# A change to a kernel

A Trainium2 kernel in Tile for eight cores. Each change is traced through the code before it is run; then its result is given, and at the end why.

## The inputs

From the reference program:

~~~python
D_MODEL = 1024
BATCH = 1
SEQ = 512
DEPTH = 2
N_META = 16
BLOCK = 128
WINDOW = 128
ATT_HEADS = 8
ATT_KV_HEADS = 2
HEAD_DIM = 64
SSM_HEADS = 16
SSM_HEAD_DIM = 64
SSM_INNER = SSM_HEADS * SSM_HEAD_DIM
SSM_GROUPS = 2
SSM_STATE = 64
SSM_CONV = 4
CONF_DIM = D_MODEL
CONF_KERNEL = 31
D_FF = 4 * D_MODEL
EPS = 1e-6
LN_EPS = 1e-5
Q_W = ATT_HEADS * HEAD_DIM
KV_W = ATT_KV_HEADS * HEAD_DIM
BC_W = SSM_GROUPS * SSM_STATE
XBC_W = SSM_INNER + 2 * BC_W
S_Q = Q_W
S_K = S_Q + KV_W
S_V = S_K + KV_W
S_Z = S_V + SSM_INNER
S_XBC = S_Z + XBC_W
IN_W = S_XBC + SSM_HEADS
MIX_W = Q_W + SSM_INNER
N_EVEN = (DEPTH + 1) // 2
N_ODD = DEPTH // 2
FRONT_PAD = BLOCK - N_META
kernel_name = "hybrid_swa_ssd_conformer_trunk"
~~~

The reference program's inputs, by name, type and shape, before any split over the cores:

~~~text
x: bfloat16 [1, 512, 1024]
meta_tokens: bfloat16 [16, 1024]
mix_norm_even: bfloat16 [1, 1024]
w_in: bfloat16 [1, 1024, 3088]
ssm_conv_w: bfloat16 [1, 4, 1280]
ssm_conv_b: bfloat16 [1, 1280]
dt_bias: bfloat16 [1, 16]
a_log: bfloat16 [1, 16]
d_skip: bfloat16 [1, 16]
ssm_norm_w: bfloat16 [1, 1024]
q_norm: bfloat16 [1, 64]
k_norm: bfloat16 [1, 64]
sinks: bfloat16 [1, 8]
w_out: bfloat16 [1, 1536, 1024]
mix_norm_odd: bfloat16 [1, 1024]
pw1_w: bfloat16 [1, 1024, 2048]
pw1_b: bfloat16 [1, 2048]
dw_w: bfloat16 [1, 31, 1024]
dw_b: bfloat16 [1, 1024]
ln_g: bfloat16 [1, 1024]
ln_b: bfloat16 [1, 1024]
pw2_w: bfloat16 [1, 1024, 1024]
pw2_b: bfloat16 [1, 1024]
mlp_norm: bfloat16 [2, 1024]
w_up: bfloat16 [2, 1024, 4096]
w_down: bfloat16 [2, 4096, 1024]
~~~

## The kernel

This version passes the check below. Parts that the changes do not touch are left out, as marked.

~~~python
import numpy as np
import ml_dtypes
import concourse.bass as bass
from concourse import mybir
BF = mybir.dt.bfloat16
F32 = mybir.dt.float32
AF = mybir.ActivationFunctionType
OP = mybir.AluOpType
AX = mybir.AxisListType
EPS = 1e-6
LN_EPS = 1e-5
NEG = -1e30
ALL = ("core_a", "core_b", "hbm")
G8 = [list(range(8))]
def input_shard_spec():
    return {
        "dt_bias": (None, ALL),
        "a_log": (None, ALL),
        "d_skip": (None, ALL),
        "sinks": (None, ALL),
        "ssm_norm_w": (None, ALL),
        "w_out": (None, None, ALL),
# ... lines 23 to 33 left out
C_ID, C_TRI, C_SEL, C_DIST = 0, 128, 256, 512
D_M1, D_CUR, D_PREV, D_M2, D_M0 = 0, 17, 145, 273, 290
D_TC, D_TP, D_TM = 435, 563, 691
D_END = 963
C_END = C_DIST + D_END
BIG = 1e30
def _consts():
# ... lines 41 to 64 left out
    c[:, C_DIST:C_END] = d
    return c.astype(ml_dtypes.bfloat16)
R_CWX, R_CWB, R_CBX, R_CBB, R_SN, R_QK, R_GO, R_GM = 0, 4, 8, 9, 10, 11, 12, 13
R_BA, R_BG, R_DWB, R_LNG, R_LNB, R_P2B, R_DW = 15, 16, 17, 18, 19, 20, 21
DBG = False
class Half:
    pass
def kernel(tc, ins, outs):
    nc = tc.nc
    out = outs[0]
    V, S, T, P, D = nc.vector, nc.scalar, nc.tensor, nc.gpsimd, nc.sync
# ... lines 76 to 81 left out
    def grp(pid):
        return pid // 4
    from contextlib import ExitStack
    with ExitStack() as es:
        W = es.enter_context(tc.sbuf_pool(name="wts", bufs=1))
        K = es.enter_context(tc.sbuf_pool(name="keep", bufs=1))
        X = es.enter_context(tc.sbuf_pool(name="tmp", bufs=2))
        RX = es.enter_context(tc.sbuf_pool(name="rx", bufs=3))
        PM = es.enter_context(tc.psum_pool(name="pm", bufs=3))
        PY = es.enter_context(tc.psum_pool(name="py", bufs=1))
        PA = es.enter_context(tc.psum_pool(name="pa", bufs=2))
        PS = es.enter_context(tc.psum_pool(name="ps", bufs=2))
        def dbg(name, ap, shape, dt):
            if DBG:
                t = nc.dram_tensor("dbg_" + name, list(shape), dt)
                nc.sync.dma_start(out=t[tuple(slice(None) for _ in shape)], in_=ap)
        def after(later, earlier, sync=False):
            cls = mybir.DependencyClass.Sync if sync else mybir.DependencyClass.NoSync
            tc.add_manual_dep(later.ins, earlier.ins.name, mybir.DependencyInfo(cls, mybir.DependencyReason.DATA), reason="order")
        xt = K.tile([80, 1024], BF, name="xt", tag="EB")
# ... lines 102 to 105 left out
        ct = W.tile([128, C_END], BF, name="ct")
        S.dma_start(out=ct[:, 0:256], in_=ctab[:, 0:256])
        gT = K.tile([128, 8], BF, name="gT")
        S.dma_start(out=gT[:], in_=ins["mix_norm_even"][0].rearrange("(k p) -> p k", p=128))
        dw_in = K.tile([31, 128], BF, name="dw_in")
        S.dma_start(out=dw_in[:], in_=ins["dw_w"][0])
        ident = ct[:, C_ID:C_ID + 128]
        tri = ct[:, C_TRI:C_TRI + 128]
        cg = W.tile([128, 2, 128], BF, name="cg")
        ones, blk64 = cg[:, 0, :], cg[:, 1, :]
        V.memset(ones, 1.0)
        e01 = W.tile([128, 2, 2], BF, name="e01")
# ... lines 118 to 120 left out
        sel2 = W.tile([16, 2, 128], F32, name="sel2")
# ... lines 122 to 124 left out
        ec = K.tile([128, 4], F32, name="ec")
# ... lines 126 to 128 left out
        def power(o, i, scale, p, bias=None):
            S.activation(o, i, AF.Ln, scale=scale, bias=ec[0:i.shape[0], 0:1] if bias is None else bias)
            return S.activation(o, o, AF.Exp, scale=p)
        zw = K.tile([128, 512], BF, name="zw")
        V.memset(zw[:], 0.0)
        def warm(n, behind=None, cols=512):
            wps = PA.tile([128, 512], F32, name="at", tag="at")
            for i in range(n):
                m = T.matmul(wps[:, 0:cols], lhsT=zw[:, 0:128], rhs=zw[:, 0:cols], start=True, stop=True)
                if i == 0 and behind is not None:
                    after(m, behind)
        beats = []
        def beat(f):
            def g(*a, **k):
                m = f(*a, **k)
                beats.append(m)
                return m
            return g
        def fill(n, cols=256):
            for m in beats:
                warm(n, m, cols)
            beats.clear()
        warm(12)
        win = W.tile([128, 8, 578], BF, name="win", tag="win")
        wi = ins["w_in"][0].rearrange("(k p) c -> p k c", p=128)
        g_s = grp(pid_s)
        offs = [(0, 768 + pid_s * 128, 128), (128, 1792 + pid_s * 128, 128), (256, 2816 + g_s * 64, 64),
                (320, 2944 + g_s * 64, 64), (384, pid_s * 64, 64), (448, 512 + g_s * 64, 64),
                (512, 640 + g_s * 64, 64), (576, 3072 + pid_s * 2, 2)]
        def load_win(idx, gate=None):
            for o, src, w in [offs[i] for i in idx]:
                d = D.dma_start(out=win[:, :, o:o + w], in_=wi[:, :, bass.ds(src, w)])
                if gate is not None:
                    after(d, gate, sync=True)
            return d
        load_win((4, 5, 6, 7))
        junk = K.tile([80, 1024], BF, name="junk", tag="EA")
        ssx = K.tile([80, 4], F32, name="ssx")
        S.activation(junk[:, 0:560], xt[:, 0:560], AF.Square, accum_out=ssx[:, 0:1])
        V.scalar_tensor_tensor(junk[:, 560:], xt[:, 560:], 1.0, xt[:, 560:], OP.mult, OP.mult, accum_out=ssx[:, 1:2])
        V.tensor_scalar(ssx[:, 2:3], ssx[:, 1:2], 1.0 / 1024, EPS, OP.mult, OP.add)
        power(ssx[:, 3:4], ssx[:, 0:1], 1.0 / 1024, -0.5, bias=ssx[:, 2:3])
        dgx = K.tile([80, 2, 80], BF, name="dgx")
        V.tensor_scalar(dgx[:, 0, :], ident[0:80, 0:80], ssx[:, 3:4], None, OP.mult)
        V.scalar_tensor_tensor(dgx[:, 1, :], ident[0:80, 0:80], ssx[:, 3:4], dgx[:, 0, :], OP.mult, OP.subtract)
        up = [PM.tile([128, 4, 80], F32, name="up", tag="mm") for _ in range(2)]
        for k in range(8):
            for lo in range(2):
                m_up = T.matmul(up[k // 4][:, k % 4, :], lhsT=xt[:, k * 128:(k + 1) * 128], rhs=dgx[:, lo, :], start=lo == 0, stop=lo == 1)
        fl = [K.tile([128, 8, 32], BF, name=f"fl{i}") for i in range(2)]
        uT = [K.tile([128, 8, 272], BF, name="uTA", tag="partA"), K.tile([128, 8, 256], BF, name="uTB", tag="partB")]
        warm(8, m_up)
        def gain_k(j, n):
            return gT[:, 4 * j:4 * j + 4].unsqueeze(2).to_broadcast([128, 4, n])
        for i in range(2):
            for j in range(2):
                v_up = V.tensor_tensor(fl[i][:, 4 * j:4 * j + 4, :], up[j][:, :, 32 * i:32 * i + 32], gain_k(j, 32), OP.mult)
        for j in range(2):
            V.tensor_tensor(uT[0][:, 4 * j:4 * j + 4, 0:16], up[j][:, :, 64:80], gain_k(j, 16), OP.mult)
        turn = []
        def in_turn(trigger):
            if turn:
                after(trigger, turn[-1])
            turn.append(trigger)
        def ag(stream, dst, src, pattern="R p f -> S p R f", kind="repeat", rows=None):
            dsts = [dst] + ([rows[0]] if rows else [])
            with tc.collective(replica_groups=G8, shared_outs=dsts, sems=len(dsts), stream=stream) as cc:
                inc = cc.remote_dma_broadcast_einops(dst, src, remote_sem=cc.sems[0], **{kind: pattern})
                in_turn(cc.last_trigger)
                cc.wait_inc(cc.sems[0], inc, acquire=[dst], expected_ns=0)
                if rows:
                    inc = cc.remote_dma_broadcast_einops(rows[0], rows[1](), remote_sem=cc.sems[1], repeat="R p f -> S (R p) f")
                    in_turn(cc.last_trigger)
                    cc.wait_inc(cc.sems[1], inc, acquire=[rows[0]])
        H = []
# ... lines 204 to 217 left out
        prm = K.tile([64, 128], BF, name="prm")
        cw = ins["ssm_conv_w"][0]
        cb = ins["ssm_conv_b"]
        sp = K.tile([128, 8], BF, name="sp")
        tb = K.tile([128, 2], F32, name="tb")
# ... lines 223 to 225 left out
            (sp[:, 4:5], ins["sinks"][0:1, :].to_broadcast([128, 1])),
            (sp[:, 5:7], ins["d_skip"][0:1, :].to_broadcast([128, 2])),
            (prm[R_QK:R_QK + 1, 0:64], ins["q_norm"][:, :]),
            (prm[R_QK:R_QK + 1, 64:128], ins["k_norm"][:, :]),
            (prm[R_SN:R_SN + 1, :], ins["ssm_norm_w"][:, :]),
            (prm[R_GO:R_GO + 1, :], ins["mix_norm_odd"][:, :]),
            (prm[R_GM:R_GM + 2, :], ins["mlp_norm"][:, :]),
        ]:
            P.dma_start(out=o, in_=src)
        def bc_cols(t, n):
            return t[:, 1024:1280].rearrange("k (s g d) -> k g s d", s=2, g=2)[:, bass.ds(g_s, 1)]
        D.dma_start(out=prm[R_CWX:R_CWX + 4, :], in_=cw[:, bass.ds(pid_s * 128, 128)])
        D.dma_start(out=prm[R_CWB:R_CWB + 4, :].rearrange("k (s d) -> k s d", s=2), in_=bc_cols(cw, 4)[:, 0])
        D.dma_start(out=prm[R_CBX:R_CBX + 1, :], in_=cb[:, bass.ds(pid_s * 128, 128)])
        D.dma_start(out=prm[R_CBB:R_CBB + 1, :].rearrange("k (s d) -> k s d", s=2), in_=bc_cols(cb, 1)[:, 0])
        D.dma_start(out=tb[:], in_=ptab[bass.ds(pid_s, 1), :].to_broadcast([128, 2]))
        load_win((2, 3))
        load_win((1,), v_up)
        D.dma_start(out=ct[:, 256:], in_=ctab[:, 256:])
        z_load = load_win((0,), v_up)
        xr = K.tile([128, 4, 128], BF, name="xr")
        xm = K.tile([16, 128], BF, name="xm")
        prm_late = [
            (R_BA, 1, ins["pw1_b"][:, bass.ds(pid_s * 128, 128)]),
            (R_BG, 1, ins["pw1_b"][:, bass.ds(pid_s * 128 + 1024, 128)]),
            (R_DWB, 1, ins["dw_b"][:, :]), (R_LNG, 1, ins["ln_g"][:, :]), (R_LNB, 1, ins["ln_b"][:, :]),
            (R_P2B, 1, ins["pw2_b"][:, :]),
        ]
        prm2 = K.tile([6, 128], BF, name="prm2")
        woa = W.tile([64, 8, 128], BF, name="woa")
        wos = W.tile([128, 8, 128], BF, name="wos")
        wup = [W.tile([128, 8, 512], BF, name="wup0"), None]
        wdn = [W.tile([128, 4, 1024], BF, name=f"wdn{i}") for i in range(2)]
        wp1 = W.tile([128, 8, 256], BF, name="wp1")
        wp2 = W.tile([128, 8, 128], BF, name="wp2")
        p1 = ins["pw1_w"][0].rearrange("(k p) c -> p k c", p=128)
        def load_mlp(L, i):
            for j in range(4):
                L.append(D.dma_start(out=wup[i][:, 2 * j:2 * j + 2, :], in_=ins["w_up"][i, j * 256:j * 256 + 256, :].rearrange("(k p) f -> p k f", p=128)))
            for j in range(4):
                L.append(D.dma_start(out=wdn[i][:, j:j + 1, :], in_=ins["w_down"][i, j * 128:j * 128 + 128, :].rearrange("(m p) f -> p m f", p=128)))
        def late_loads():
            L = []
# ... lines 269 to 282 left out
            for j in range(2):
                k = slice(4 * j, 4 * j + 4)
                L.append(D.dma_start(out=wp2[:, k, :], in_=ins["pw2_w"][0].rearrange("(k p) d -> p k d", p=128)[:, k, :]))
            return L
        def paced(L, depth, gate=None):
            for i, d in enumerate(L):
                if i >= depth:
                    after(d, L[i - depth], sync=True)
                elif gate is not None:
                    after(d, gate, sync=True)
        spf = K.tile([128, 8], F32, name="spf")
        after(V.tensor_copy(spf[:, 0:4], sp[:, 0:4]), v_up)
        na = K.tile([128, 2], F32, name="na")
        S.activation(na[:], spf[:, 2:4], AF.Exp)
        V.tensor_scalar(na[:], na[:], -1.0, None, OP.mult)
        pp = PS.tile([128, 64], BF, name="pp", tag="sd")
        T.transpose(pp[:, 0:15], prm[0:15, :], ident[0:15, 0:15])
        pc = K.tile([128, 24], F32, name="pc")
        after(V.tensor_copy(pc[:, 0:15], pp[:, 0:15]), v_up)
        def col(r):
            return pc[:, r:r + 1]
        V.tensor_scalar(pc[0:64, R_QK:R_QK + 1], pc[0:64, R_QK:R_QK + 1], 0.125, None, OP.mult)
        cdx = K.tile([128, 9, 128], BF, name="cdx")
        for i in (4, 5, 6, 7, 0, 1, 2, 3):
            cdx_last = V.tensor_scalar(cdx[:, i, :], ident, col(R_CWX + i), None, OP.mult)
        after(V.tensor_copy(spf[:, 4:5], sp[:, 4:5]), v_up)
        after(V.tensor_tensor(cdx[:, 8, :].rearrange("p (h d) -> p h d", h=2), ident.rearrange("p (h d) -> p h d", h=2),
                              sp[:, 5:7].unsqueeze(2).to_broadcast([128, 2, 64]), OP.mult), v_up)
        bias = K.tile([128, D_END], BF, name="bias")
        neg = K.tile([128, 128], BF, name="neg")
        after(V.tensor_scalar(neg[:], tri, 1.0, -NEG, OP.subtract, OP.mult), v_up)
        def make_bias(kT_op):
            after(V.tensor_scalar(bias[:], ct[:, C_DIST:C_END], tb[:, 0:1], None, OP.mult), kT_op)
            for o in (D_M1, D_M2, D_M0):
                V.tensor_copy(bias[:, o + 16:o + 17], sp[:, 4:5])
            sk = K.tile([32, 1], F32, name="sk")
            V.tensor_tensor(sk[:], spf[0:32, 4:5], ident[0:32, 16:17], OP.mult)
            V.tensor_scalar(bias[0:32, D_TM:D_TM + 272], bias[0:32, D_TM:D_TM + 272], sk[:], None, OP.add)
        pc2 = K.tile([128, 6], F32, name="pc2")
        dwd = K.tile([128, 31, 128], BF, name="dwd")
        gl = K.tile([128, 30 + 528], BF, name="gl")
        V.memset(gl[:, 0:30], 0.0)
        def conv_taps():
            pw = PS.tile([128, 64], BF, name="pp", tag="sd")
            T.transpose(pw[:, 0:31], dw_in[:], ident[0:31, 0:31])
            cf = K.tile([128, 31], F32, name="cf")
            after(V.tensor_copy(cf[:], pw[:, 0:31]), v_up)
            for k in range(31):
                t = (V if k < 15 else P).tensor_scalar(dwd[:, k, :], ident, cf[:, k:k + 1], None, OP.mult)
                if k < 15:
                    after(t, cdx_last)
            return [t]
        conv_taps()
        xraw = K.tile([128, 3 + 528], BF, name="xraw")
        braw = K.tile([128, 3 + 528], BF, name="braw")
        V.memset(xraw[:, 0:3], 0.0)
        V.memset(braw[:, 0:3], 0.0)
        kT = K.tile([64, 528], BF, name="kT")
        kM = K.tile([64, 17], BF, name="kM")
        V.memset(kM[:, 16:17], 0.0)
        vt = K.tile([128, 5, 128], BF, name="vt")
        P.memset(vt[:, :, 64:128], 1.0)
        P.memset(vt[0:32, 0, 0:64], 0.0)
        st = K.tile([64, 128], F32, name="st")
        def residual():
            hp = PM.tile([128, 528], BF, name="hp", tag="mm")
            T.transpose(hp[:, 0:16], xm[:], ident[0:16, 0:16])
            for b in range(4):
                T.transpose(hp[:, 16 + b * 128:144 + b * 128], xr[:, b, :], ident)
            for h in H:
                h.h = X.tile([128, h.nt], F32, name=f"h0{h.s}", tag="hx" + h.s)
                S.copy(h.h[:], hp[:, h.t0:h.t0 + h.nt])
        def sigmoid_of(e, o):
            S.activation(o, e, AF.Exp, scale=-1.0)
            S.activation(o, o, AF.Ln, bias=1.0)
            return S.activation(o, o, AF.Exp, scale=-1.0)
        def silu_from(ps, outs_, n, fbias, nm):
            c = X.tile([128, 272], F32, name="c" + nm, tag="sc", bufs=4)[:, 0:n]
            e = X.tile([128, 272], F32, name="e" + nm, tag="se", bufs=4)[:, 0:n]
            if fbias is None:
                V.tensor_scalar(c, ps, -43.0, None, OP.max)
            else:
                V.tensor_scalar(c, ps, fbias, -43.0, OP.add, OP.max)
            yield
            S.activation(e, c, AF.Exp, scale=-1.0)
            yield
            S.activation(e, e, AF.Ln, bias=1.0)
            yield
            S.activation(e, e, AF.Exp, scale=-1.0)
            for o, (p0, p1_) in outs_:
                V.tensor_tensor(o, c[p0:p1_], e[p0:p1_], OP.mult)
        def proj(h, o):
            nt, u = h.nt, uT[h.i]
            ps = PM.tile([128, 272], F32, name="mm", tag="mm")
            for k in range(8):
                m = T.matmul(ps[:, 0:nt], lhsT=win[:, k, o:o + 128], rhs=u[:, k, :], start=k == 0, stop=k == 7)
            return ps[:, 0:nt]
        def stage_qk(h):
            nt, u, s = h.nt, uT[h.i], h.s
            nb = len(h.blk)
            ps = proj(h, 384)
            sq = X.tile([128, 272], BF, name="sq", tag="sq")
            S.activation(sq[:, 0:nt], ps, AF.Square)
            yield
            ms = PA.tile([128, 512], F32, name="at", tag="at")[:, 0:nt]
            beat(T.matmul)(ms, lhsT=blk64, rhs=sq[:, 0:nt], start=True, stop=True)
            rq = X.tile([128, 272], F32, name="rq", tag="rq")
            power(rq[:, 0:nt], ms, 1.0, -0.5)
            yield
            h.qT = K.tile([64, 272], BF, name="qT" + s)
            V.scalar_tensor_tensor(h.qT[:, 0:nt], ps[0:64], pc[0:64, R_QK:R_QK + 1], rq[0:64, 0:nt], OP.mult, OP.mult)
            kT_op = V.scalar_tensor_tensor(kT[:, h.t0:h.t0 + nt], ps[64:128], pc[64:128, R_QK:R_QK + 1], rq[64:128, 0:nt], OP.mult, OP.mult)
            if h.i == 0:
                V.tensor_copy(kM[:, 0:16], kT[:, 0:16])
                h.kT_op = kT_op
        def stage_vdt(h):
            nt, u, s = h.nt, uT[h.i], h.s
            nb = len(h.blk)
            h.dt = K.tile([128, 3, 2], F32, name="dt" + s)
            h.ahl = K.tile([128, 3, 4], BF, name="ahl" + s)
            if h.i == 0:
                V.memset(h.dt[:, 0, :], 0.0)
            pvt = PM.tile([128, 512], F32, name="mm", tag="mm")
# ... lines 406 to 416 left out
            e1 = X.tile([128, 3, 2], F32, name="e1", tag="e1")[:, 0:nb, :]
# ... lines 418 to 422 left out
            ad = X.tile([128, 3, 2], F32, name="ad", tag="ad")[:, 0:nb, :]
# ... lines 424 to 426 left out
        def stage_bc(h):
            nt, u, s = h.nt, uT[h.i], h.s
            nb = len(h.blk)
            ps = proj(h, 256)
            S.copy(braw[:, 3 + h.t0:3 + h.t0 + nt], ps)
        def stage_x(h):
            nt, u, s = h.nt, uT[h.i], h.s
            nb = len(h.blk)
            ps = proj(h, 128)
            S.copy(xraw[:, 3 + h.t0:3 + h.t0 + nt], ps)
        def stage_sconv(h, part):
            nt, s = h.nt, h.s
            if part == "b":
                h.Bt = K.tile([64, 272], BF, name="Bt" + s)
                h.Ct = K.tile([64, 272], BF, name="Ct" + s)
                outs_, c0, raw, b = [(h.Bt[:, 0:nt], (0, 64)), (h.Ct[:, 0:nt], (64, 128))], 4, braw, R_CBB
            else:
                h.xs = K.tile([128, 272], BF, name="xs" + s)
                outs_, c0, raw, b = [(h.xs[:, 0:nt], (0, 128))], 0, xraw, R_CBX
            ps = PM.tile([128, 272], F32, name="mm", tag="mm")[:, 0:nt]
            for k in range(4):
                T.matmul(ps, lhsT=cdx[:, c0 + k, :], rhs=raw[:, h.t0 + k:h.t0 + k + nt], start=k == 0, stop=k == 3)
            yield from silu_from(ps, outs_, nt, col(b), part + s)
        def stage_z(h):
            nt, s = h.nt, h.s
            ps = proj(h, 0)
            h.sz = K.tile([128, 272], F32, name="sz" + s)
            yield from silu_from(ps, [(h.sz[:, 0:nt], (0, 128))], nt, None, "z" + s)
        def stage_att(h):
            s, nt = h.s, h.nt
            nb = len(h.blk)
            nm = K.tile([128, 3], BF, name="nm" + s)
            for c, (o, L) in enumerate(h.blk):
# ... lines 460 to 464 left out
                elif b == 1:
                    pieces, bo = [(kM[:], 17), (kc, 128)], D_M1
                else:
                    pieces, bo = [(kc, 128), (kT[:, h.t0 + o - 128:h.t0 + o], 128), (kM[:], 17)], D_CUR
                n = sum(x[1] for x in pieces)
                sc = PA.tile([128, 512], F32, name="at", tag="at")
                T.matmul(sc[0:L, 0:n], lhsT=ident[0:L, 0:L], rhs=bias[0:L, bo:bo + n], start=True, stop=True)
                f = 0
                for kk, m in pieces:
                    beat(T.matmul)(sc[0:L, f:f + m], lhsT=q, rhs=kk, start=False, stop=True, skip_group_check=True)
                    f += m
                V.tensor_reduce(nm[0:L, c:c + 1], sc[0:L, 0:n], AX.X, OP.max, negate=True)
                yield
            sm = PA.tile([128, 512], F32, name="at", tag="at")
            if h.i == 0:
                T.matmul(sm[0:17, 0:nt], lhsT=ident[0:17, 0:17], rhs=bias[0:17, D_TM:D_TM + 272], start=True, stop=True)
            else:
                T.matmul(sm[0:17, 0:nt].rearrange("p (c f) -> p c f", c=2), lhsT=ident[0:17, 0:17],
                         rhs=bias[0:17, D_TM + 144:D_TM + 272].unsqueeze(1).to_broadcast([17, 2, 128]), start=True, stop=True)
            T.matmul(sm[0:17, 0:nt], lhsT=kM[:], rhs=h.qT[:, 0:nt], start=False, stop=True, skip_group_check=True)
            slots = []
            for c, (o, L) in enumerate(h.blk):
# ... lines 487 to 491 left out
            sT = PA.tile([128, 512], F32, name="at", tag="at")
            if h.i == 0:
                T.matmul(sT[:, 0:384], lhsT=ident, rhs=bias[:, D_TC - 128:D_TC + 256], start=True, stop=True)
            else:
                T.matmul(sT[:, 0:512].rearrange("p (c f) -> p c f", c=2), lhsT=ident,
                         rhs=bias[:, D_TC:D_TC + 256].unsqueeze(1).to_broadcast([128, 2, 256]), start=True, stop=True)
            for i, (c, o, p) in enumerate(slots):
                k0 = h.t0 + o - 128 * p
                beat(T.matmul)(sT[:, i * 128:i * 128 + 128], lhsT=kT[:, k0:k0 + 128], rhs=h.qT[:, o:o + 128],
                         start=False, stop=True, skip_group_check=True)
            yield
            f = 0
            for c, (o, L) in enumerate(h.blk):
                npc = min(h.b0 + c, 2)
                beat(T.matmul)(sm[0:17, o:o + L], lhsT=nm[0:L, c:c + 1].to_broadcast([L, 17]), rhs=ident[0:L, 0:L],
                         start=False, stop=True, skip_group_check=True)
                if npc:
                    T.matmul(sT[:, f:f + 128 * npc].rearrange("p (c f) -> p c f", c=npc), lhsT=nm[:, c:c + 1].to_broadcast([128, 128]),
                             rhs=ident.unsqueeze(1).to_broadcast([128, npc, 128]), start=False, stop=True, skip_group_check=True)
                    f += 128 * npc
            pT = X.tile([128, 512], BF, name="pT", tag="pT")
            pM = X.tile([32, 272], BF, name="pM", tag="pM")
# ... lines 514 to 516 left out
            ov = PA.tile([128, 512], F32, name="at", tag="at")
            T.matmul(ov[:, 0:nt], lhsT=vt[0:17, 0, :], rhs=pM[0:17, 0:nt], start=True, stop=True)
            for i, (c, o, p) in enumerate(slots):
                beat(T.matmul)(ov[:, o:o + 128], lhsT=vt[:, h.b0 + c - p, :], rhs=pT[:, i * 128:i * 128 + 128],
                         start=False, stop=True, skip_group_check=True)
            rr = X.tile([64, 272], F32, name="rr", tag="rr")
            S.activation(rr[:, 0:nt], ov[64:128, 0:nt], AF.Ln)
            S.activation(rr[:, 0:nt], rr[:, 0:nt], AF.Exp, scale=-1.0)
            yield
            h.att = K.tile([64, 272], BF, name="att" + s)
            V.tensor_tensor(h.att[:, 0:nt], ov[0:64, 0:nt], rr[:, 0:nt], OP.mult)
            h.rxa = K.tile([64, 8, h.nt], BF, name="rxa" + s)
# ... lines 529 to 531 left out
        def stage_decay(h):
            cum = PS.tile([128, 512], F32, name="sd", tag="sd")
# ... lines 534 to 536 left out
            for g in [[0], [1, 2]] if h.i == 0 else [[0, 1]]:
                nc_ = len(g)
                L = h.blk[g[0]][1]
# ... lines 540 to 542 left out
                else:
                    bct = PA.tile([128, 512], F32, name="at", tag="at")[:, 0:512]
                bc = bct.rearrange("p (c h l) -> p c h l", c=nc_, h=2)
                cbp = cum[:, 8 * len(h.decay):]
                for lo in range(2):
                    T.matmul(cbp[0:L, 0:2 * nc_].rearrange("p (c h) -> p c h", c=nc_), lhsT=tri[0:L, 0:L],
                             rhs=h.ahl[0:L, c0:c0 + nc_, 2 * lo:2 * lo + 2], start=not todo and lo == 0, stop=True, skip_group_check=True)
                for i in range(nc_):
                    for hd in range(2):
                        for lo in range(2):
                            T.matmul(bc[:, i, hd, :], lhsT=h.ahl[0:L, c0 + i, 2 * lo + hd:2 * lo + hd + 1].to_broadcast([L, 128]),
                                     rhs=tri[0:L, 0:L], start=L == 128 and i + hd + lo == 0, stop=True, skip_group_check=True)
                nac = X.tile([128, 4], F32, name="nac", tag=f"nac{L}")
                V.tensor_scalar(nac[0:L, 0:2 * nc_], cbp[0:L, 0:2 * nc_], -1.0, None, OP.mult)
                E = K.tile([128, nc_, 2, L], F32, name=f"E{L}" + s, tag=("E16" if L == 16 else "EA" if h.i == 0 else "EB"))
                Ec = K.tile([64, nc_, 2, L], F32, name=f"Ec{L}" + s)
                h.decay[c0] = (E, Ec)
                S.activation(Ec, bc[0:64], AF.Exp)
                todo.append((L, nc_, bc, nac, E))
            yield
            for L, nc_, bc, nac, E in todo:
                for i in range(nc_):
                    T.matmul(bc[0:L, i], lhsT=ident[0:L, 0:L], rhs=neg[0:L, 0:L].unsqueeze(1).to_broadcast([L, 2, L]),
                             start=False, stop=True, skip_group_check=True)
                for i in range(nc_):
                    for hd in range(2):
                        S.activation(E[0:L, i, hd, :], bc[0:L, i, hd, :], AF.Exp, bias=nac[0:L, 2 * i + hd:2 * i + hd + 1])
        def stage_ssd(h):
            s, nt = h.s, h.nt
            y = PY.tile([128, 512], F32, name="y", tag="y")
            T.matmul(y[:, 0:nt], lhsT=cdx[:, 8, :], rhs=h.xs[:, 0:nt], start=True, stop=True)
            groups = [[0], [1, 2]] if h.i == 0 else [[0, 1]]
            for g in groups:
                nc_ = len(g)
                L = h.blk[g[0]][1]
                o0 = h.blk[g[0]][0]
                c0 = g[0]
                first = h.i == 0 and c0 == 0
                E, Ec = h.decay[c0]
                tp = PS.tile([128, 2, 256], BF, name="sd", tag="sd")
                for i in range(nc_):
                    o = o0 + i * L
                    T.transpose(tp[0:L, i, 128:192], h.Bt[:, o:o + L], ident[0:64, 0:64])
                    T.transpose(tp[0:L, i, 0:128], h.xs[:, o:o + L], ident)
                cbp = PS.tile([128, 512], F32, name="sd", tag="sd")
                for i in range(nc_):
                    o = o0 + i * L
                    T.matmul(cbp[0:L, i * 128:i * 128 + L], lhsT=h.Bt[:, o:o + L], rhs=h.Ct[:, o:o + L], start=True, stop=True)
                xdt = K.tile([128, nc_, 2, 64], BF, name=f"xdt{L}" + s)
                dtb = h.dt[0:L, c0:c0 + nc_, :].unsqueeze(3).to_broadcast([L, nc_, 2, 64])
                V.tensor_tensor(xdt[0:L], tp[0:L, 0:nc_, 0:128].rearrange("p c (h d) -> p c h d", h=2), dtb, OP.mult)
                Bk = K.tile([128, nc_, 64], BF, name=f"Bk{L}" + s)
                S.copy(Bk[0:L], tp[0:L, 0:nc_, 128:192])
                xw = K.tile([128, nc_, 2, 64], BF, name=f"xw{L}" + s)
                V.tensor_tensor(xw[0:L], xdt[0:L], E[0:L, :, :, L - 1:L].to_broadcast([L, nc_, 2, 64]), OP.mult)
                Wt = K.tile([128, nc_, 2, L], BF, name=f"Wt{L}" + s)
                V.tensor_tensor(Wt[0:L], E[0:L], cbp[0:L, 0:256].rearrange("p (c l) -> p c l", c=2)[:, 0:nc_, 0:L].unsqueeze(2).to_broadcast([L, nc_, 2, L]), OP.mult)
                yield
                if not first:
                    CE = K.tile([64, nc_, 2, L], BF, name="CE" + s)
                    V.tensor_tensor(CE, Ec, h.Ct[:, o0:o0 + nc_ * L].rearrange("p (c l) -> p c l", c=nc_).unsqueeze(2).to_broadcast([64, nc_, 2, L]), OP.mult)
                yield
                sp_ = PS.tile([128, 512], F32, name="sd", tag="sd")
                for i in range(nc_):
                    T.matmul(sp_[0:64, i * 128:i * 128 + 128], lhsT=Bk[0:L, i, :], rhs=xw[0:L, i].rearrange("p h d -> p (h d)"), start=True, stop=True)
                for i in range(nc_):
                    o = o0 + i * L
                    for hd in range(2):
                        pr = slice(hd * 64, hd * 64 + 64)
                        T.matmul(y[pr, o:o + L], lhsT=xdt[0:L, i, hd, :], rhs=Wt[0:L, i, hd, :], start=False, stop=True, skip_group_check=True)
                yield
                for i in range(nc_):
                    o = o0 + i * L
                    if not first:
                        for hd in range(2):
                            pr = slice(hd * 64, hd * 64 + 64)
                            T.matmul(y[pr, o:o + L], lhsT=self_sb[0][:, pr], rhs=CE[:, i, hd, :], start=False, stop=True, skip_group_check=True)
                    if first:
                        V.tensor_copy(st[:], sp_[0:64, 0:128])
# ... lines 622 to 625 left out
                    if not (h.i == 1 and i == nc_ - 1):
                        sb = X.tile([64, 128], BF, name="sb", tag="sb")
# ... lines 628 to 630 left out
            yz = K.tile([128, 272], F32, name="yz" + s)
            V.tensor_tensor(yz[:, 0:nt], y[:, 0:nt], h.sz[:, 0:nt], OP.mult)
            h.mx = K.tile([128, 272], BF, name="mx" + s)
            S.mul(h.mx[:, 0:nt], yz[:, 0:nt], col(R_SN))
            h.rxs = RX.tile([128, 8, nt], BF, name="rxs" + s, tag="rx" + s)
# ... lines 636 to 638 left out
        def ssq_rows(src, n, nm, behind=None):
            mid = mids.pop(nm, "")
            def make():
                sq = X.tile([128, 272], BF, name="sq", tag="sq")
                S.activation(sq[:, 0:n], src, AF.Square)
                go(mid)
                ps = PS.tile([128, 512], F32, name="sd", tag="sd") if nm[0] == "y" else PA.tile([128, 512], F32, name="at", tag="at")
                m = T.matmul(ps[0:1, 0:n], lhsT=ones[:, 0:1], rhs=sq[:, 0:n], start=True, stop=True)
                if behind is not None:
                    after(m, behind)
                pay = K.tile([1, n], BF, name="py" + nm)
                S.copy(pay[:], ps[0:1, 0:n])
                return pay[:]
            rx = K.tile([8, n], BF, name="ry" + nm)
            return rx, make
        def row_power(rx, n, lhsT, scale, p, tag):
            ps = PA.tile([128, 512], F32, name="at", tag="at")
            T.matmul(ps[:, 0:n], lhsT=lhsT, rhs=rx[:, 0:n], start=True, stop=True)
            rb = X.tile([128, 272], F32, name=tag, tag=tag)
            power(rb[:, 0:n], ps[:, 0:n], scale, p)
            return rb
        def send_h(h, pay, nm, behind=None):
            n = pay.shape[1]
            h.rx = RX.tile([128, 8, n], BF, name="rh" + nm, tag="rx" + h.s)
            h.rq, make = ssq_rows(h.h[:], n, nm, behind)
            ag(h.s, h.rx[:], pay[:], rows=(h.rq[:], make))
        def stage_wout(h):
            nt = h.nt
            pa = PM.tile([128, 272], F32, name="mm", tag="mm")[:, 0:nt]
# ... lines 668 to 674 left out
            for g in range(2):
                ps.append(PM.tile([128, 272], F32, name="mm", tag="mm")[:, 0:nt])
# ... lines 677 to 679 left out
        def stage_fin(h, nm, gain, behind=None):
# ... lines 681 to 684 left out
            hg = X.tile([128, 272], F32, name="hg", tag="hg")[:, 0:nt]
            V.tensor_scalar(hg, h.h[:], gain, None, OP.mult)
            V.tensor_tensor(rb[1][:, 0:nt], rb[1][:, 0:nt], ps[1], OP.mult)
            pay = K.tile([128, nt], BF, name="ph" + nm)
# ... lines 689 to 692 left out
        def psum_mm(i):
            pool, tag = ((PM, "mm"), (PS, "sd"), (PY, "y"), (PM, "mm"), (PS, "sd"))[i % 5]
            return pool.tile([128, 512], F32, name=tag, tag=tag)
        def stage_up(h, layer, n, behind=None):
            ms = range(4)
            h.a = X.tile([128, 4, 272], BF, name="a", tag="a")
            a = h.a
            for m in ms:
                ps = psum_mm(m)[:, 0:n]
                for k in range(8):
                    mu = T.matmul(ps, lhsT=wup[layer][:, k, m * 128:(m + 1) * 128], rhs=h.rx[:, k, :], start=k == 0, stop=k == 7)
                    h.up_last = mu
                    if k == 0 and m == ms[0] and behind is not None:
                        after(mu, behind)
                rl = X.tile([128, 272], F32, name="rl", tag="rl")
                if m % 2 == 0:
                    S.activation(rl[:, 0:n], ps, AF.Relu)
                    S.activation(a[:, m, 0:n], rl[:, 0:n], AF.Square)
                else:
                    V.tensor_scalar(rl[:, 0:n], ps, 0.0, None, OP.max)
                    V.tensor_tensor(a[:, m, 0:n], rl[:, 0:n], rl[:, 0:n], OP.mult)
                yield
        def stage_down(h, layer, n, nm):
            a = h.a
            part = K.tile([128, 8, n], BF, name="part" + nm, tag="part" + h.s)
            for d in range(8):
# ... lines 719 to 721 left out
                if d % 2 == 0:
                    S.copy(part[:, d, :], ps)
                else:
                    V.tensor_copy(part[:, d, :], ps)
                if d < 7:
                    yield
            h.rbs = row_power(h.rq, n, ones[0:8, :], 1.0 / 1024, -1.0, "rb0")
            h.red = RX.tile([128, 8, n], BF, name="red" + nm, tag="rx" + h.s)
            ag(h.s, h.red[:], part[:], "R p S f -> S p R f", "rearrange")
        def stage_res(h, n, nm, gain, nm2):
            red, rbs = h.red, h.rbs
            hg = X.tile([128, 272], F32, name="hg", tag="hg")[:, 0:n]
            S.mul(hg, h.h[:], gain)
            t = X.tile([128, 272], F32, name="t", tag="t")
            ps = psum_mm(0)[:, 0:n]
            for r in range(8):
                h.red_last = T.matmul(ps, lhsT=ident, rhs=red[:, r, :], start=r == 0, stop=r == 7)
            V.tensor_tensor(t[:, 0:n], ps, rbs[:, 0:n], OP.mult)
            pay = K.tile([128, n], BF, name="ph" + nm2)
            h.pay_op = V.scalar_tensor_tensor(pay[:], t[:, 0:n], gain, hg, OP.mult, OP.add)
            hn = X.tile([128, n], F32, name="hm" + nm, tag="hx" + h.s)
# ... lines 743 to 746 left out
        def col2(r):
            return pc2[:, r - R_BA:r - R_BA + 1]
        def conf_params():
            pp2 = PS.tile([128, 64], BF, name="pp2", tag="sd")
            T.transpose(pp2[:, 0:6], prm2[:], ident[0:6, 0:6])
            V.tensor_copy(pc2[:, 0:6], pp2[:, 0:6])
        def stage_conf1(h):
# ... lines 754 to 756 left out
            pg = PM.tile([128, 272], F32, name="mm", tag="mm")[:, 0:n]
# ... lines 758 to 761 left out
            gg = X.tile([128, 272], F32, name="gg", tag="gg")[:, 0:n]
# ... lines 763 to 765 left out
            pa = PM.tile([128, 272], F32, name="mm", tag="mm")[:, 0:n]
            for k in range(8):
                T.matmul(pa, lhsT=wp1[:, k, 0:128], rhs=h.rx[:, k, :], start=k == 0, stop=k == 7)
            aa = X.tile([128, 272], F32, name="aa", tag="aa")[:, 0:n]
            V.tensor_tensor(aa, pa, rbs[:, 0:n], OP.mult)
            th = X.tile([128, 272], F32, name="eg", tag="th")[:, 0:n]
            sigmoid_of(gg, th)
            V.scalar_tensor_tensor(gl[:, 30 + h.t0:30 + h.t0 + n], aa, col2(R_BA), th, OP.add, OP.mult)
        def stage_conv(h):
            ps = PM.tile([128, 272], F32, name="mm", tag="mm")[:, 0:256]
            t1 = (16, 272)[h.i]
            for k in range(31):
                T.matmul(ps, lhsT=dwd[:, k, :], rhs=gl[:, t1 + k:t1 + k + 256], start=k == 0, stop=k == 30)
                if k in (10, 20):
                    yield
            h.c = K.tile([128, 256], BF, name="c" + h.s)
            V.tensor_scalar(h.c[:], ps, col2(R_DWB), None, OP.add)
            sq = X.tile([128, 272], BF, name="sq", tag="sq")
            S.activation(sq[:, 0:256], ps, AF.Square, bias=col2(R_DWB))
            yield
            pst = PS.tile([128, 512], F32, name="sd", tag="sd")
            T.matmul(pst[0:2, 0:256], lhsT=e01[:, 0, :], rhs=h.c[:], start=True, stop=False)
            T.matmul(pst[0:2, 0:256], lhsT=e01[:, 1, :], rhs=sq[:, 0:256], start=False, stop=True)
            pay = K.tile([2, 256], F32, name="pl" + h.s)
            rx = K.tile([16, 256], F32, name="rl" + h.s)
# ... lines 791 to 793 left out
        def stage_ln(h):
            rx = h.rxl
            pm = PA.tile([128, 512], F32, name="at", tag="at")
# ... lines 797 to 799 left out
            m2 = X.tile([128, 272], F32, name="rb1", tag="rb1")[:, 0:256]
            S.activation(m2, pm[:, 0:256], AF.Square)
            t = X.tile([128, 272], F32, name="gg", tag="gg")[:, 0:256]
# ... lines 803 to 807 left out
            th = X.tile([128, 272], F32, name="el", tag="th")[:, 0:256]
# ... lines 809 to 813 left out
            sv = K.tile([128, 256], BF, name="sv" + h.s)
            V.tensor_tensor(sv[:], t, th, OP.mult)
            h.rxc = RX.tile([128, 8, 256], BF, name="rxc" + h.s, tag="rx" + h.s)
            ag(h.s, h.rxc[:], sv[:], "R p f -> S p R f")
        def stage_conf2(h, nm, gain):
            o = 16 if h.i == 0 else 0
            h0 = h.h[:, o:o + 256]
            hg = X.tile([128, 272], F32, name="hg", tag="hg")[:, 0:256]
            V.tensor_scalar(hg, h0, col2(R_P2B), gain, OP.add, OP.mult)
            ps = PM.tile([128, 272], F32, name="mm", tag="mm")[:, 0:256]
            for r in range(8):
                h.pw2_last = T.matmul(ps, lhsT=wp2[:, r, :], rhs=h.rxc[:, r, :], start=r == 0, stop=r == 7)
            pay = K.tile([128, 256], BF, name="ph" + nm)
            h.pay_op = V.scalar_tensor_tensor(pay[:], ps, gain, hg, OP.mult, OP.add)
            hn = X.tile([128, 256], F32, name="hc" + h.s, tag="hx" + h.s)
            V.scalar_tensor_tensor(hn[:], ps, col2(R_P2B), h0, OP.add, OP.add)
            h.h = hn
            dbg("h3" + h.s, h.h[:], [128, 256], F32)
            send_h(h, pay, nm)
        def stage_turn(h):
            hl = K.tile([128, 2, 256], BF, name="hl" + h.s)
            V.tensor_copy(hl[:, 0, :], h.h[:])
            V.tensor_tensor(hl[:, 1, :], h.h[:], hl[:, 0, :], OP.subtract)
            h.hT = hT = K.tile([128, 2, 128], F32, name="hT" + h.s)
            h.rc = rc = K.tile([128, 2], F32, name="rc" + h.s)
            ps = PA.tile([128, 512], F32, name="at", tag="at")
            yield
            for b in range(2):
                for lo in range(2):
                    T.matmul(ps[:, b * 128:b * 128 + 128], lhsT=hl[:, lo, b * 128:b * 128 + 128], rhs=ident, start=lo == 0, stop=lo == 1)
                T.matmul(ps[:, 256 + b:257 + b], lhsT=h.rq[:, b * 128:b * 128 + 128], rhs=ones[0:8, 0:1], start=True, stop=True)
            V.tensor_copy(hT[:], ps[:, 0:256].rearrange("p (b d) -> p b d", b=2))
            power(rc[:], ps[:, 256:258], 1.0 / 1024, -1.0)
        def stage_last(h):
            h.last = []
            reds = RX.tile([128, 2, 8, 128], BF, name="rd" + h.s, tag="rx" + h.s)
            for b in range(2):
                part = K.tile([128, 8, 128], BF, name=f"pt{b}{h.s}", tag=f"pt{b}")
                for c in range(2):
                    ps = psum_mm(2 * b + c)
                    for m in range(4):
                        T.matmul(ps[:], lhsT=h.a[:, m, b * 128:b * 128 + 128], rhs=wdn[1][:, m, c * 512:c * 512 + 512], start=m == 0, stop=m == 3)
                    (S.copy if c == 0 else V.tensor_copy)(part[:, 4 * c:4 * c + 4, :], ps[:].rearrange("p (r d) -> p r d", r=4))
                    if c == 0:
                        yield
# ... lines 859 to 862 left out
        def stage_out(h):
            ros = RX.tile([128, 2, 8, 128], BF, name="ro" + h.s, tag="rx" + h.s)
            for b, red, hT, rc in h.last:
                ps = PA.tile([128, 512], F32, name="at", tag="at")
                for r in range(8):
                    h.red_last = T.matmul(ps[:, 0:128], lhsT=ident, rhs=red[:, r, :], start=r == 0, stop=r == 7)
                fo = K.tile([128, 128], BF, name=f"fo{b}{h.s}")
                V.scalar_tensor_tensor(fo[:], ps[:, 0:128], rc[:, b:b + 1], hT[:, b, :], OP.mult, OP.add)
# ... lines 871 to 875 left out
        A, B = H
        def loads():
            L = late_loads()
            paced(L, 3)
            wup[1] = None
            h_loads.append(L)
        def loads1():
            wup[1] = W.tile([128, 8, 512], BF, name="wup1", tag="win")
            L2 = []
            load_mlp(L2, 1)
            paced(h_loads[0][-1:] + L2, 1)
        h_loads = []
        mids = {}
        made = {
            "qk": stage_qk, "vdt": stage_vdt, "bc": stage_bc, "x": stage_x, "z": stage_z,
            "b": lambda h: stage_sconv(h, "b"), "sx": lambda h: stage_sconv(h, "x"),
            "dec": stage_decay, "att": stage_att, "ssd": stage_ssd, "wout": stage_wout,
            "fin": lambda h: stage_fin(h, "1" + h.s, col(R_GM)),
            "up0": lambda h: stage_up(h, 0, h.nt), "dn0": lambda h: stage_down(h, 0, h.nt, "1" + h.s),
            "res": lambda h: stage_res(h, h.nt, "1" + h.s, col(R_GO), "2" + h.s),
            "conf": stage_conf1, "conv": stage_conv, "ln": stage_ln,
            "pw": lambda h: stage_conf2(h, "3" + h.s, pc[:, R_GM + 1:R_GM + 2]),
            "turn": stage_turn, "up1": lambda h: stage_up(h, 1, 256), "last": stage_last, "out": stage_out,
            "bias": lambda h: make_bias(h.dt_op), "load": lambda h: loads(), "load1": lambda h: loads1(),
            "resid": lambda h: residual(), "par": lambda h: conf_params(),
        }
        live = {}
        def go(script):
            for w in script.split():
                w, _, n = w.partition("*")
                for _ in range(int(n or 1)):
                    if w not in live:
                        live[w] = made[w[:-1]]({"A": A, "B": B}[w[-1]]) or iter(())
                    next(live[w], None)
        PE, ACT, DVE = mybir.EngineType.PE, mybir.EngineType.Activation, mybir.EngineType.DVE
        with tc.manual_schedule(engines={PE, ACT, DVE}):
            go("qkA bcA qkA xA bA qkA bA qkB sxA bA sxA bA vdtA sxA vdtA bA sxA vdtA biasA")
            go("decA bcB attA qkB xB decA attA qkB loadA")
            go("zA attA vdtB zA attA zA zA ssdA bB ssdA vdtB ssdA sxB attA bB ssdA sxB vdtB attA bB sxB decB bB sxB attA decB bB")
            go("ssdA sxB ssdA ssdA zB attB ssdA zB attB zB ssdA zB ssdA residA load1A attB ssdB")
            go("ssdB attB woutA ssdB attB ssdB attB ssdB parA")
            go("woutA ssdB woutA finA")
            go("woutB woutB up0A up0A woutB finB up0A up0A")
            go("dn0A*8 up0B up0B resA up0B up0B dn0B*3 confA dn0B*5")
            go("confA confA confA resB convA convA convA confB convA confB confB lnA confB lnA lnA lnA lnA convB*4")
            go("pwA lnB lnB turnA up1A turnA up1A lnB up1A lnB up1A lnB lastA*2 pwB turnB lastA*2 turnB up1B*2 outA*2 up1B*2 lastB*4 outB*2")
~~~

## The check

Each version is built for the chip and then run in the instruction-level simulator with its race detector on. The run must end, and the outputs must be finite and agree with the reference within bounds. A version can fail by a data race, a semaphore race, a deadlock, NaN or inf, wrong values, a read of memory that it has not written, or a refusal by the build. The simulator fills memory that was never written with NaN and refuses most reads of bytes that still belong to an earlier tile. Tile gives a tile its slot at its first write; tiles of one tag take their slots in the order in which the code first writes them, while other ready work may be reordered; a deadlock over slots is found when the kernel is built. The race detector takes semaphore waits and drains, with what follows from them, as order. Queue order serves between TensorE's matmuls and transposes, except in the row-tile case below; on another engine it does not order a compute instruction's write after an earlier compute instruction's read, whatever the distance. It also counts as data races, when nothing orders them, two engines on one PSUM bank and 32-partition quadrant, reads included; two matmuls from different row tiles of one tiling mode into one bank and quadrant; and two Pool instructions in which different Q7 cores both read or both write the same 16 partitions, the cores being counted from each operand's start partition. A wait on an engine's compute instruction covers its earlier compute instructions. Most reads of SBUF or PSUM bytes last written under another tensor's name are refused, padding included.

## Change 1, to the kernel above

~~~diff
--- before.py
+++ after.py
@@ -161,7 +161,7 @@
                 if gate is not None:
                     after(d, gate, sync=True)
             return d
-        load_win((4, 5, 6, 7))
+        load_win((7, 6, 2, 3, 1))
         junk = K.tile([80, 1024], BF, name="junk", tag="EA")
         ssx = K.tile([80, 4], F32, name="ssx")
         S.activation(junk[:, 0:560], xt[:, 0:560], AF.Square, accum_out=ssx[:, 0:1])
@@ -239,10 +239,9 @@
         D.dma_start(out=prm[R_CBX:R_CBX + 1, :], in_=cb[:, bass.ds(pid_s * 128, 128)])
         D.dma_start(out=prm[R_CBB:R_CBB + 1, :].rearrange("k (s d) -> k s d", s=2), in_=bc_cols(cb, 1)[:, 0])
         D.dma_start(out=tb[:], in_=ptab[bass.ds(pid_s, 1), :].to_broadcast([128, 2]))
-        load_win((2, 3))
-        load_win((1,), v_up)
+        load_win((4, 5), v_up)
+        load_win((0,), v_up)
         D.dma_start(out=ct[:, 256:], in_=ctab[:, 256:])
-        z_load = load_win((0,), v_up)
         xr = K.tile([128, 4, 128], BF, name="xr")
         xm = K.tile([16, 128], BF, name="xm")
         prm_late = [
@@ -327,12 +326,15 @@
             T.transpose(pw[:, 0:31], dw_in[:], ident[0:31, 0:31])
             cf = K.tile([128, 31], F32, name="cf")
             after(V.tensor_copy(cf[:], pw[:, 0:31]), v_up)
-            for k in range(31):
-                t = (V if k < 15 else P).tensor_scalar(dwd[:, k, :], ident, cf[:, k:k + 1], None, OP.mult)
-                if k < 15:
-                    after(t, cdx_last)
-            return [t]
-        conv_taps()
+            for k in range(15, 31):
+                P.tensor_scalar(dwd[:, k, :], ident, cf[:, k:k + 1], None, OP.mult)
+            def rest():
+                for k in range(15):
+                    V.tensor_scalar(dwd[:, k, :], ident, cf[:, k:k + 1], None, OP.mult)
+                    if k % 3 == 2:
+                        yield
+            return rest
+        taps = conv_taps()
         xraw = K.tile([128, 3 + 528], BF, name="xraw")
         braw = K.tile([128, 3 + 528], BF, name="braw")
         V.memset(xraw[:, 0:3], 0.0)
@@ -377,6 +379,12 @@
             for k in range(8):
                 m = T.matmul(ps[:, 0:nt], lhsT=win[:, k, o:o + 128], rhs=u[:, k, :], start=k == 0, stop=k == 7)
             return ps[:, 0:nt]
+        ycur = [None]
+        def new_y():
+            ycur[0] = PY.tile([128, 512], F32, name="y", tag="y")
+            T.matmul(ycur[0][:, 0:512], lhsT=zw[:, 0:128], rhs=zw[:, 0:512], start=True, stop=True, skip_group_check=True)
+        def fill():
+            T.matmul(ycur[0][:, 272:512], lhsT=zw[:, 0:128], rhs=zw[:, 0:240], start=False, stop=True, skip_group_check=True)
         def stage_qk(h):
             nt, u, s = h.nt, uT[h.i], h.s
             nb = len(h.blk)
@@ -569,8 +577,8 @@
                         S.activation(E[0:L, i, hd, :], bc[0:L, i, hd, :], AF.Exp, bias=nac[0:L, 2 * i + hd:2 * i + hd + 1])
         def stage_ssd(h):
             s, nt = h.s, h.nt
-            y = PY.tile([128, 512], F32, name="y", tag="y")
-            T.matmul(y[:, 0:nt], lhsT=cdx[:, 8, :], rhs=h.xs[:, 0:nt], start=True, stop=True)
+            y = ycur[0]
+            T.matmul(y[:, 0:nt], lhsT=cdx[:, 8, :], rhs=h.xs[:, 0:nt], start=False, stop=True, skip_group_check=True)
             groups = [[0], [1, 2]] if h.i == 0 else [[0, 1]]
             for g in groups:
                 nc_ = len(g)
@@ -896,6 +904,7 @@
             "conf": stage_conf1, "conv": stage_conv, "ln": stage_ln,
             "pw": lambda h: stage_conf2(h, "3" + h.s, pc[:, R_GM + 1:R_GM + 2]),
             "turn": stage_turn, "up1": lambda h: stage_up(h, 1, 256), "last": stage_last, "out": stage_out,
+            "taps": lambda h: taps(), "newy": lambda h: new_y(),
             "bias": lambda h: make_bias(h.dt_op), "load": lambda h: loads(), "load1": lambda h: loads1(),
             "resid": lambda h: residual(), "par": lambda h: conf_params(),
         }
@@ -904,17 +913,19 @@
             for w in script.split():
                 w, _, n = w.partition("*")
                 for _ in range(int(n or 1)):
+                    if w == "f":
+                        fill()
+                        continue
                     if w not in live:
                         live[w] = made[w[:-1]]({"A": A, "B": B}[w[-1]]) or iter(())
                     next(live[w], None)
         PE, ACT, DVE = mybir.EngineType.PE, mybir.EngineType.Activation, mybir.EngineType.DVE
         with tc.manual_schedule(engines={PE, ACT, DVE}):
-            go("qkA bcA qkA xA bA qkA bA qkB sxA bA sxA bA vdtA sxA vdtA bA sxA vdtA biasA")
-            go("decA bcB attA qkB xB decA attA qkB loadA")
-            go("zA attA vdtB zA attA zA zA ssdA bB ssdA vdtB ssdA sxB attA bB ssdA sxB vdtB attA bB sxB decB bB sxB attA decB bB")
-            go("ssdA sxB ssdA ssdA zB attB ssdA zB attB zB ssdA zB ssdA residA load1A attB ssdB")
-            go("ssdB attB woutA ssdB attB ssdB attB ssdB parA")
-            go("woutA ssdB woutA finA")
+            go("newyA vdtA bcA vdtA xA tapsA tapsA bA vdtA tapsA bA decA sxA bA decA bA qkA tapsA sxA bcB sxA qkA sxA tapsA ssdA vdtB qkA")
+            go("biasA ssdA ssdA xB ssdA bB vdtB loadA attA bB sxB ssdA attA bB sxB vdtB ssdA attA bB sxB ssdA decB attA zA ssdA sxB attA")
+            go("decB ssdA attA zA attA zA zA ssdA newyB residA load1A qkB zB ssdB qkB zB ssdB qkB zB zB ssdB attB attB")
+            go("attB ssdB woutA attB ssdB ssdB attB parA attB")
+            go("woutA woutA finA")
             go("woutB woutB up0A up0A woutB finB up0A up0A")
             go("dn0A*8 up0B up0B resA up0B up0B dn0B*3 confA dn0B*5")
             go("confA confA confA resB convA convA convA confB convA confB confB lnA confB lnA lnA lnA lnA convB*4")
~~~

### Trace

1. The hunks in order.
- `load_win((7, 6, 2, 3, 1))` replaces `(4, 5, 6, 7)`: the order of the early DMAs into `win`.
- `load_win((4, 5), v_up)` and `load_win((0,), v_up)` become the later loads. The name `z_load` disappears.
- `conv_taps` now writes `dwd[:, 15:31]` on Pool at once and returns a generator function for taps 0 to 14 on VectorE.
- `new_y` and `fill` are new: a PY tile, tag "y" (1 slot), zeroed by a 512-column matmul. `fill` rebinds an earlier name.
- `stage_ssd` takes `y = ycur[0]`, and its first matmul gets `start=False`.
- `made` gains "taps" and "newy"; `go` gains "f".
- The scripts for lines 1 to 6 are reordered, touching tags "mm" (3 slots), "at" (2), "sd" (2) and "y" (1).

2. `win` loads. All eight index entries still appear: 7, 6, 2, 3, 1, then 4, 5, 0. Destinations and widths come from `offs`, unchanged. `proj` reads columns 384:512 (entries 4, 5), 256:384 (2, 3), 128:256 (1) and 0:128 (0), each written under the name `win`, and Tile makes the semaphores. The gate `v_up` is a VectorE op that needs none of `win`. `z_load` has no printed reader; part of `late_loads` is left out and stays unjudged. Closed as far as printed.

3. Taps. Does the generator write all fifteen? It yields after k = 2, 5, 8, 11, 14. The first script line holds `tapsA` five times: two after `xA`, then one each after `vdtA`, `qkA` and the last `sxA`. Trip 1 writes k = 0..2, trip 3 writes 6..8, trip 5 writes 12..14. `convA` reads `dwd` much later. `cf` is filled by `V.tensor_copy(cf[:], pw[:, 0:31])` before both halves, and Pool touches only SBUF. Closed.

4. `y` accumulation. `new_y` issues a `start=True` matmul over `[128, 512]` fp32, one whole bank across four quadrants, with `zw` zero on both sides. Every bit is then set and every value is 0. The Trainium skill's PSUM page says a matmul without the first flag adds where the bit is set, so `cdx[:, 8, :]` times `h.xs` with `start=False` adds onto 0. The value is the same as before. `fill()` is never called, because no script contains the word `f`. Closed.

5. Generator counts for `ssd`. Part of the loop is left out. The old scripts give `ssdA` 10 calls and `ssdB` 6. The new ones give `ssdA` 1 + 7 + 2 = 10 and `ssdB` 3 + 3 = 6. `zA` gets 1 + 3 = 4, all before the tenth `ssdA`, and `zB` gets 4 before the last `ssdB`. `newyB` follows the tenth `ssdA`, whose `yz` is the last reader of A's `y`. The single PY slot is therefore free when B's `y` is first written. Closed.

6. Other counts and producers. `vdtA` 3, `bA` 4 (the old fifth call was an empty one), `sxA` 4, `qkA` 3, `decA` 2, `attA` 5 + 2 = 7, `attB` 2 + 4 = 6, `bB` 4, `sxB` 4, `qkB` 3, `decB` 2. `decA` comes after the third `vdtA`, which makes `h.ahl`. `biasA` precedes `attA`. `ssdA` follows complete `bA`, `sxA` and `decA`. Closed.

7. "mm" slots. In line 1 the `vdtA` tile may stay open while `bcA`, `xA` and `bA` pass; each of those is read in its own step, so at most two are open at once. Late in the line, `qkA`'s `ps` and `vdtB`'s `pvt` are open together, 2 of 3. Closed.

8. "sd" slots. At the seventh `ssdA`, `sp_` of the second group is open. `decB` then opens `cum`, making 2 of 2. The printed lines of trips 8 and 9 allocate no further "sd" tile. It fits on the printed lines.

9. "at" slots, bufs=2, around `decB`. In `stage_decay` the branch `else: bct = PA.tile([128, 512], F32, name="at", tag="at")[:, 0:512]` is read as `"p (c h l) -> p c h l", c=nc_, h=2`. For B, nc_ = 2 and L = 128, so 2 x 2 x 128 = 512 columns: B's group matches this branch exactly. The condition itself is left out, but a 16-long block cannot match that shape, since one chunk would give l = 256. After the first `decB` call, `Ec` has read `bc[0:64]`, yet the second call still writes `bc[0:L, i]` with `neg` and reads it into `E`. The slot is thus held from the first `decB` to the second.

10. What lies between the two `decB` calls? The new line 2 ends `decB attA zA ssdA sxB attA`, and line 3 begins `decB`. Which trips are these two `attA`? Line 2 has `attA` after `loadA` (trip 1) and after two `ssdA` calls (trips 2 and 3), then `decB`, then trips 4 and 5. A has three blocks, since `stage_ssd` uses groups `[0], [1, 2]`, and the block loop yields once per block with `sc` read by `V.tensor_reduce` in the same trip. Trips 1 to 3 are therefore the blocks and leave no "at" tile open.

11. Trip 4 runs `sm = PA.tile(...)` with its matmuls, then `sT = PA.tile(...)` with its matmuls, then yields. Both need to stay: trip 5 adds `nm` into `sm[0:17, ...]` and `sT[:, f:...]` with `start=False`, and only afterwards can `pT` and `pM` be made from them. Open tiles at `sT`'s first write: `bct` of B, `sm`, `sT`. That is three on two slots.

12. Can anything release a slot earlier? `tc.manual_schedule(engines={PE, ACT, DVE})` fixes the order on TensorE, ScalarE and VectorE as written. `sT`'s first matmul waits for `bct` or `sm`. `bct` is released after `E`'s activations, which need the `neg` matmuls of the second `decB`, later on TensorE than `sT`. `sm` needs its `nm` matmul, also later on TensorE. Each release stands behind the waiting instruction, so the cycle is closed.

13. Do left-out lines alter this? A hidden yield between `sm` and `sT` would only move `sT` to trip 5, still before the second `decB`. Was the old order different here? It had `decB bB sxB attA decB`, and that `attA` was trip 7, long after `sm` and `sT` were opened in trip 4. By then at most `ov` and `bct` were open, two of two. The suspicion is not closed; it holds.

14. Remaining places. `decA` holds its "at" tile across `sxA bA`, which open none. `qkB`'s `ms` comes after the seventh `attA`. `attB` trip 3 opens `sm` and `sT` after `decB` is done. No further fault on the printed lines.

15. Weighing. The value and ordering changes of steps 2 to 6 hold. Steps 9 to 13 give three live "at" tiles on two slots under a fixed engine order. This is certain on every schedule and met while slots are assigned, before any simulation. The forecast is a slot deadlock found by the build.

Verdict before the run: it deadlocks (chance of passing: 4 in 100).

### Result

The version deadlocked.

~~~text
concourse.bass_interp.DeadlockException: Deadlock detected!
Tile wup1_763 (needed by I-764, InstDMACopy from kernel.py::263) is waiting for a slot of tag 'win' of pool 'wts' (bufs=1); all of that tag's slots are held by win_159.
Tile at_667 (needed by I-668, InstMatmult from kernel.py::502) is waiting for a slot of tag 'at' (without tag= or offset=, a tile's tag is its name) of pool 'pa' (bufs=2); all of that tag's slots are held by at_648, at_664.
If the tiles on a line above must be live at the same time, raise bufs= for their tag or give some of them another tag.
Core 0, ins I-669, InstMatmult from kernel.py::143 deadlocked waiting for instruction I-668, InstMatmult from kernel.py::502 to start in instruction I-669
Core 0, ins I-670, InstMatmult from kernel.py::143 deadlocked waiting for instruction I-668, InstMatmult from kernel.py::502 to start in instruction I-670
Core 0, ins I-670, InstMatmult from kernel.py::143 deadlocked waiting for instruction I-669, InstMatmult from kernel.py::143 to start in instruction I-670
Core 0, ins I-671, InstMatmult from kernel.py::143 deadlocked waiting for instruction I-670, InstMatmult from kernel.py::143 to start in instruction I-671
Core 0, ins I-673, InstMatmult from kernel.py::380 deadlocked waiting for instruction I-671, InstMatmult from kernel.py::143 to start in instruction I-673
Core 0, ins I-674, InstMatmult from kernel.py::380 deadlocked waiting for instruction I-673, InstMatmult from kernel.py::380 to start in instruction I-674
Core 0, ins I-675, InstMatmult from kernel.py::380 deadlocked waiting for instruction I-674, InstMatmult from kernel.py::380 to start in instruction I-675
Core 0, ins I-676, InstMatmult from kernel.py::380 deadlocked waiting for instruction I-675, InstMatmult from kernels/tile_own_3
~~~

## Trying a fix

Steps 9 to 13 found this: at_667 is `sT`, line 502 its first matmul; at_648 is B's `bct`, at_664 is `sm`. I-669 to I-676 queue behind I-668. The wup1_763 line follows: `qkB` and `zB` still read `win` after `load1A`. The message is cut.

~~~diff
--- before.py
+++ after.py
@@ -923,6 +923,6 @@
         with tc.manual_schedule(engines={PE, ACT, DVE}):
             go("newyA vdtA bcA vdtA xA tapsA tapsA bA vdtA tapsA bA decA sxA bA decA bA qkA tapsA sxA bcB sxA qkA sxA tapsA ssdA vdtB qkA")
-            go("biasA ssdA ssdA xB ssdA bB vdtB loadA attA bB sxB ssdA attA bB sxB vdtB ssdA attA bB sxB ssdA decB attA zA ssdA sxB attA")
-            go("decB ssdA attA zA attA zA zA ssdA newyB residA load1A qkB zB ssdB qkB zB ssdB qkB zB zB ssdB attB attB")
+            go("biasA ssdA ssdA xB ssdA bB vdtB loadA attA bB sxB ssdA attA bB sxB vdtB ssdA attA bB sxB ssdA decB zA decB attA ssdA sxB attA")
+            go("ssdA attA zA attA zA zA ssdA newyB residA qkB zB load1A ssdB qkB zB ssdB qkB zB zB ssdB attB attB")
             go("attB ssdB woutA attB ssdB ssdB attB parA attB")
             go("woutA woutA finA")
~~~

Both `decB` calls now precede the fourth `attA`, when no `sc` tile is open, so `bct` is released by earlier instructions and `sm` and `sT` take the two slots. Of the PSUM tags, `zA` between them opens only an "mm" tile; in the first `decB` "sd" holds `sp_` and `cum`, two of two. `load1A` now follows the last `proj`. Call counts stay equal. A left-out line of `stage_ssd` or `stage_wout`, or a race hidden behind the deadlock, remains the main risk. Chance of passing: 82 in 100.

The patched version passed the check.

The run confirms that completing both `decB` calls before the fourth `attA` cures the fault in the check; the patched version was not run on a chip. It gives up having `attA`, `ssdA` and `sxB` between the `decB` calls; `zA` remains. That "sd" then holds `sp_` and `cum` rests on left-out yields. The `load1A` move was not tested alone, so its need is not proven: `win` is released once its pending reads are done, wherever `load1A` stands.

## Why change 1 failed

The deciding rule, that a tile waits until a slot of its tag is free, comes from the message. With TensorE held to script order, a release that needs a later matmul cannot come. Before the change, the `attA` between the two `decB` calls was the seventh, after `sm` and `sT` had received their last matmuls. The build meets this while ordering instructions, before anything reaches a chip.

On a chip. The build stops while the instructions are being ordered, so no program exists and nothing reaches a chip.

The trace in hindsight. The forecast of a deadlock was right, and steps 9 to 12 decided it.

The recount agrees: `attA` 7 calls with 5 in the second line, `ssdA` 10, `ssdB` 6, five `tapsA`, all eight `win` entries. The patched version keeps these counts.

Step 8 rested on left-out lines for the seventh `ssdA` reaching `sp_`, and step 9 inferred an unprinted condition. The message names `at_648` by its name, "at", and a number, not by its stage. That it is B's `bct` is inferred from the order of the tiles, and the patch, which puts the second `decB` before the first write of `sT`, bears this out. Step 13's bound of two needs no unprinted yield; one before `ov` would only make `ov` and `bct` open together.

That the patched version passed settles that the new `y` and `taps` code passes the check. The `win` wait went unmentioned in the trace. It appears in the message as a further wait, on `proj` calls held up behind the stalled matmul, and no run shows it to be a fault of its own.

To carry over. When a fixed engine script is reordered, list for each call the tiles of one tag that stay open until a later call of the same stage, and count them at every first write between those two calls against `bufs`, the tile being written included. A count above `bufs` deadlocks when every release that could free a slot depends on an instruction ordered behind the waiting one.
